# A change to a kernel

A Trainium2 kernel in Tile. Each change is traced through the code before it is run; then its result is given, and at the end why.

## The inputs

From the reference program:

~~~python
D_MODEL = 1024
BATCH = 1
SEQ = 1024
DEPTH = 1
DEC_BATCH = 8
DEC_SEQ = 4
PAST_LEN = 4096
PAGE_SIZE = 128
GROUP_WIDTH = D_MODEL // 2
MIX_WIDTH = 4 * GROUP_WIDTH
CONV_W = 4
GDN_HEADS = 4
GDN_DK = GROUP_WIDTH // GDN_HEADS
GDN_DV = GDN_DK
GDN_CHUNK = 64
SSD_HEADS = 8
SSD_P = GROUP_WIDTH // SSD_HEADS
SSD_GROUPS = 2
SSD_N = 64
SSD_CHUNK = 64
FOX_HEADS = 8
FOX_DH = GROUP_WIDTH // FOX_HEADS
FOX_BLOCK = 128
MEM_LEN = 256
MEM_HEADS = 4
MEM_DH = GROUP_WIDTH // MEM_HEADS
GDN_QKV = 3 * GROUP_WIDTH
SSD_XBC = GROUP_WIDTH + 2 * SSD_GROUPS * SSD_N
FOX_QKV = 3 * GROUP_WIDTH
IN_SPLITS = (GDN_QKV, GDN_HEADS, GDN_HEADS, GROUP_WIDTH,
             SSD_XBC, SSD_HEADS, GROUP_WIDTH,
             FOX_QKV, FOX_HEADS, GROUP_WIDTH,
             GROUP_WIDTH, GROUP_WIDTH)
N_IN = sum(IN_SPLITS)
DEEPNORM_ALPHA = (2 * DEPTH) ** 0.25
DEEPNORM_BETA = (8 * DEPTH) ** -0.25
EPS = 1e-6
NEG_BIG = -1e30
kernel_name = "hymba_gdn_ssd_fox_memory_deepnorm_step"
~~~

The reference program's inputs, by name, type and shape:

~~~text
x_prompt: float32 [1, 1024, 1024]
x_sample: float32 [8, 4, 1024]
state_gdn_conv: float32 [1, 8, 3, 1536]
state_gdn: float32 [1, 8, 4, 128, 128]
state_ssd_conv: float32 [1, 8, 3, 768]
state_ssd: float32 [1, 8, 8, 64, 64]
cache_fox_k: float32 [1, 320, 128, 8, 64]
cache_fox_v: float32 [1, 320, 128, 8, 64]
cache_fox_logf: float32 [1, 320, 128, 8]
cache_mem_k: float32 [1, 8, 256, 4, 128]
cache_mem_v: float32 [1, 8, 256, 4, 128]
page_table: int32 [8, 32]
mem_prompt: float32 [1, 256, 1024]
w_in: float32 [1, 1024, 6424]
gdn_conv_w: float32 [1, 4, 1536]
gdn_conv_b: float32 [1, 1536]
gdn_a_log: float32 [1, 4]
gdn_dt_bias: float32 [1, 4]
gdn_norm_w: float32 [1, 128]
ssd_conv_w: float32 [1, 4, 768]
ssd_conv_b: float32 [1, 768]
ssd_a_log: float32 [1, 8]
ssd_dt_bias: float32 [1, 8]
ssd_d: float32 [1, 8]
ssd_norm_w: float32 [1, 512]
fox_f_bias: float32 [1, 8]
w_mem_kv: float32 [1, 1024, 1024]
w_out: float32 [1, 2048, 1024]
ln_g: float32 [1, 1024]
ln_b: float32 [1, 1024]
~~~

## The kernel

This version passes the check below. Parts that the changes do not touch are left out, as marked.

~~~python
from contextlib import ExitStack, nullcontext
import numpy as np
import concourse.bacc as bacc
import concourse.bass as bass
import concourse.tile as tile
from concourse import mybir
from concourse.bass_utils import run_bass_kernel_spmd
F32 = mybir.dt.float32
F32R = mybir.dt.float32r
BF16 = mybir.dt.bfloat16
I32 = mybir.dt.int32
U32 = mybir.dt.uint32
# ... lines 13 to 17 left out
T = 1024
# ... lines 19 to 21 left out
KD = 8
JW = 352
# ... lines 24 to 34 left out
NM, NF = 2, 2
KC = 2
NA, NW = 2, 2
KO = (8, 0)
MARK = (0, 0, 1, 1, 2, 2, 3, 3, 4, 4)
_C = {}
def _const_packs():
# ... lines 42 to 51 left out
    sb = p // 4 == f // 4
# ... lines 53 to 107 left out
def run(gen):
    for _ in gen:
        pass
# ... lines 111 to 133 left out
def _bc(ap, n):
    s = list(ap.shape)
    return ap.unsqueeze(len(s)).to_broadcast(s + [n])
class K:
    def __init__(self, tc, I, O, ctx):
        self.tc, self.nc, self.I, self.O, self.ctx = tc, tc.nc, I, O, ctx
# ... lines 140 to 145 left out
    def c(self, name, rows=128):
        pk, a, b = _C[name]
        return self.C[pk][:rows, a:b]
    def load_const(self, pk, pool, eng=None):
# ... lines 150 to 152 left out
    def pool(self, name, bufs=1, space=None, ctx=None, side=None):
        kw = {"reuse_waits": "tile"} if space is None else {"space": space}
        if side:
            kw["side"] = side
        return (ctx or self.ctx).enter_context(self.tc.tile_pool(name=name, bufs=bufs, **kw))
    def g(self, name):
        pool, tag, bufs = self.bank[_TAG[name]]
        return pool.tile([128, 512], F32, tag=tag, name=name, bufs=bufs)
    def psum(self, name, ctx, side=None, **tags):
        kw = {"side": side} if side else {}
        pool = ctx.enter_context(self.tc.tile_pool(name=name, bufs=1, space=PSUM, reuse_waits="tile", **kw))
        for t, n in tags.items():
            self.bank[t] = (pool, t, n)
    def copy(self, out, in_, eng=None):
        if eng is None:
            eng = "sv"[self.n_evac % 2]
            self.n_evac += 1
        if eng == "s":
            self.nc.scalar.copy(out, in_)
        else:
            self.nc.vector.tensor_copy(out, in_)
    def tr(self, out, in_, n=128):
        self.nc.tensor.transpose(out, in_, self.c("ident", n)[:, :n])
    def setup(self):
# ... lines 177 to 184 left out
        self.pv = cp.tile([128, 95], F32, name="pv")
# ... lines 186 to 203 left out
        self.mixD = [d(f"mixD{g}", 128, 4, T) for g in range(4)]
# ... lines 205 to 217 left out
    def start(self, mem):
# ... lines 219 to 221 left out
        W, rows, P = [], [], [[self.g(f"i{3 * t + j}")[:, :JW] for j in range(3)] for t in range(2)]
# ... lines 223 to 225 left out
        for k in range(KD):
            r = self.row_tile("xr")[:, :TT]
            if k == 0:
                w0 = self.I["w_in"][_TILES["cq0"]]
                wr = self.row_tile("mrow")[:, :KD * 128].rearrange("p (k c) -> p k c", k=KD)
                W.append([self.mx.tile([128, KD, 128], F32R, tag="m" + p, name="m" + p, bufs=NM) for p in "hl"])
# ... lines 232 to 281 left out
        (eng or self.se).tensor_tensor(out=l, in0=r, in1=h.bitcast(F32), op=ALU.subtract)
# ... lines 283 to 299 left out
    def projt(self, name, evac, W=None):
# ... lines 301 to 314 left out
    def small(self):
# ... lines 316 to 326 left out
        bias = self.sv[:, 0:20]
# ... lines 328 to 358 left out
        mr = w.tile([128, 20], F32, tag="mr", name="mr", bufs=1)
# ... lines 360 to 366 left out
        gam = self.gam = cp.tile([128, 9, 20], F32, name="gam")
# ... lines 368 to 370 left out
        E = w.tile([128, 8, 8], F32, tag="E", name="E", bufs=1)
# ... lines 372 to 378 left out
        p2 = self.g("cs2")
# ... lines 380 to 415 left out
    def row(self, c, out, eng=None):
        return (eng or self.nc.sync).dma_start(out, self.gS[8 * c:8 * c + 8, :].rearrange("n t -> (n t)").unsqueeze(0).to_broadcast([128, T]))
    def fox_qk(self, which, hp, W=None, done=None):
# ... lines 419 to 460 left out
    def fox(self, hp, ended):
# ... lines 462 to 465 left out
        for h2 in range(2):
            hd = 2 * hp + h2
            a = slice(64 * h2, 64 * h2 + 64)
            q1, k1, k2 = (fx.tile([128, T], F32R, tag=n, name=n, bufs=2) for n in ("q1", "k1", "k2"))
# ... lines 470 to 482 left out
            for m in range(4):
                pair = (2 * m, 2 * m + 1)
                mns, Ss = {}, {}
                for qt in pair:
# ... lines 487 to 489 left out
                    for i, (c0, c1) in enumerate(ch):
# ... lines 491 to 494 left out
                        last = c1 == n
# ... lines 496 to 499 left out
                        nc.vector.tensor_tensor_reduce(out=S[:, :w], in0=p[:, :w], in1=cB[:, c0:c1], op0=ALU.add, op1=ALU.min,
                                                       scale=1.0, scalar=3e38, accum_out=mn[:, i:i + 1])
# ... lines 502 to 509 left out
                for i in range(len(ch)):
                    nb = {qt: min(4, qt + 1 - 4 * i) for qt in pair}
# ... lines 512 to 531 left out
                for half, qt in enumerate(pair):
# ... lines 533 to 536 left out
    def fox_norm(self, hp, g2, rs):
# ... lines 538 to 542 left out
        for a in range(2):
            p = self.g("fr")
            rr = fx.tile([128, 512], F32, tag="S", name="rr", bufs=4)
            nc.scalar.copy(rr.rearrange("p (b c) -> p b c", c=64), _bc(ri[:, 4 * a:4 * a + 4, :].rearrange("p b c -> p (b c)"), 64))
            for b in range(4):
                self.tr(p[:, b * 128:(b + 1) * 128], rr[:, b * 128:(b + 1) * 128])
            s = slice(512 * a, 512 * a + 512)
            nc.vector.tensor_tensor(out=g2[:, s], in0=p, in1=g2[:, s], op=ALU.mult)
            if a == 1:
                nc.scalar.dma_start(self.mixD[2][:, hp, :], g2)
            yield
    def decode(self):
# ... lines 555 to 563 left out
        self.tr(p[:8, :NS], self.gam[:NS, 8, 12:20], NS)
# ... lines 565 to 572 left out
        for gr in range(2):
            ix = dp.tile([128, 32], I32, tag="ix", name="ix", bufs=2)
            nc.scalar.dma_start(ix, I["pt"][4 * gr:4 * gr + 4, :].unsqueeze(1).to_broadcast([4, 32, 32]))
            nc.vector.tensor_scalar(out=ix, in0=ix, scalar1=8.0, scalar2=self.c("hcol"), op0=ALU.mult, op1=ALU.add)
            st = [None, None, None, dp.tile([128, 512], F32, name=f"Oacc{gr}")]
            for j in range(32):
# ... lines 579 to 581 left out
                cb = dp.tile([128, 128], F32, tag="cb", name="cb", bufs=3)
                nc.vector.tensor_tensor_scan(out=cb, data0=lf, data1=self.zcol.to_broadcast([128, 128]),
                                             initial=0.0 if j == 0 else st[2], op0=ALU.add, op1=ALU.add)
                st[2] = cb[:, 127:128]
                kv = [self.page(gr * 4 + b, j) for b in range(4)]
                self.decode_block(QD, gr, st, cb, 128, lambda hp, b: kv[b][:, hp * 128:(hp + 1) * 128], lambda b: kv[b][:, 512:1024])
                yield
            last = dp.tile([128, 1], F32, name=f"last{gr}")
            nc.vector.tensor_copy(last, st[2])
            cb = dp.tile([128, NS], F32, name=f"cnew{gr}")
            nc.vector.scalar_tensor_tensor(out=cb, in0=cn, scalar=last, in1=self.c(f"dnew{gr}"), op0=ALU.add, op1=ALU.add)
            state.append((st, cb))
        for gr in range(2):
            st, cb = state[gr]
            self.decode_block(QD, gr, st, cb, NS, lambda hp, b: self.ks[:, hp, :], lambda b: self.vs)
# ... lines 597 to 600 left out
            nc.vector.scalar_tensor_tensor(out=w.rearrange("p (h d) -> p h d", d=64), in0=w.rearrange("p (h d) -> p h d", d=64),
                                           scalar=r1, in1=_bc(self.c("dmask"), 64), op0=ALU.mult, op1=ALU.mult)
# ... lines 603 to 606 left out
            self.tr(p[:, 0:128], o2.rearrange("p a d -> p (a d)"))
            pv = p[:, 0:128].rearrange("p (b h t) -> p h b t", b=4, h=8)
            for hp in range(4):
                for h2 in range(2):
                    r = slice(64 * h2, 64 * h2 + 64)
                    c = slice(16 * gr, 16 * gr + 16)
                    nc.vector.tensor_tensor(out=self.ms[r, 8 + hp, c].rearrange("p (b t) -> p b t", t=4), in0=pv[r, 2 * hp + h2],
                                            in1=self.gs[r, 8 + hp, c].rearrange("p (b t) -> p b t", t=4), op=ALU.mult)
            yield
    def decode_block(self, QD, gr, st, cb, n, key, value):
# ... lines 617 to 625 left out
        nc.vector.tensor_tensor_reduce(out=S[:, 0:n], in0=ps[:, 0:n], in1=cb, op0=ALU.add, op1=ALU.min, scale=1.0, scalar=3e38,
                                       accum_out=mb[:, 0:1])
        if m is not None:
            nc.vector.tensor_tensor(out=mb[:, 0:1], in0=mb[:, 0:1], in1=m, op=ALU.min)
            nc.scalar.activation(out=mb[:, 1:2], in_=m, func=AF.Exp, scale=-1.0, bias=mb[:, 0:1])
        nc.scalar.activation(out=S[:, 0:n], in_=S[:, 0:n], func=AF.Exp, scale=-1.0, bias=mb[:, 0:1], accum_out=mb[:, 2:3])
# ... lines 632 to 635 left out
        self.tr(pt[:n, 0:128], S[:, 0:n])
        P = dp.tile([128, 128], F32, tag="dP", name="dP", bufs=3)
        nc.scalar.copy(P[:n], pt[:n, 0:128])
# ... lines 639 to 649 left out
        after = self.tc.issue_after(self.pages[-4].ins) if len(self.pages) >= 4 else nullcontext()
# ... lines 651 to 654 left out
    def mem(self):
# ... lines 656 to 659 left out
        for a in range(2):
# ... lines 661 to 663 left out
            nc.scalar.copy(h[:, k, :], r)
            nc.vector.tensor_tensor(out=l[:, k, :], in0=r, in1=h[:, k, :].bitcast(F32), op=ALU.subtract)
        W = [self.load_w(self.I["w_mem"][0], mem=True)]
        yield
        for i in range(8):
            if i < 7:
                W.append(self.load_w(self.I["w_mem"][i + 1], mem=True))
            t = mx.tile([128, 256], F32, tag="mt", name="mt", bufs=2)
            yield from self.proj_g(None, lambda j, o, ps: self.copy(t, ps), xh=h, xl=l, width=256, jw=256,
                                   W=W[i])
# ... lines 674 to 676 left out
            else:
                nc.scalar.dma_start(O["mvT"][:, i - 4, :], t)
                p = self.g("mv")
                for m in range(2):
                    self.tr(p[:, m * 128:(m + 1) * 128], t[:, m * 128:(m + 1) * 128])
                t = mx.tile([128, 256], F32, tag="mt", name="mvt", bufs=2)
                self.copy(t, p[:, 0:256])
# ... lines 684 to 695 left out
    def cross(self, h):
# ... lines 697 to 707 left out
        for a in range(2):
            PT = dm.tile([128, 2, 512], F32, tag="PT", name="PT", bufs=2)
            for b2 in range(2):
# ... lines 711 to 716 left out
                P = dm.tile([128, 512], F32, tag="P", name="P", bufs=2)
                for b in range(2):
                    n = 4 * a + 2 * b2 + b
                    s = slice(b * 256, (b + 1) * 256)
                    nc.scalar.activation(out=P[:, s], in_=p[:, s], func=AF.Exp, scale=-1.0, bias=mn[:, b:b + 1], accum_out=rs[:, n:n + 1])
                pT = self.g("cT")
                for m in range(2):
                    for b in range(2):
                        self.tr(pT[:, (2 * m + b) * 128:(2 * m + b + 1) * 128], P[:, b * 256 + m * 128:b * 256 + (m + 1) * 128])
                self.copy(PT[:, :, b2 * 256:(b2 + 1) * 256], pT.rearrange("p (m c) -> p m c", m=2))
# ... lines 727 to 734 left out
        for a in range(2):
            p = self.g("cr")
            for b in range(4):
                n = 4 * a + b
                self.tr(p[:, b * 128:(b + 1) * 128], rs[:, n:n + 1].to_broadcast([128, 128]))
            s = slice(512 * a, 512 * a + 512)
            nc.vector.tensor_tensor(out=g2[:, s], in0=p, in1=g2[:, s], op=ALU.mult)
        nc.scalar.dma_start(self.mixD[3][:, h, :], g2)
    def bexpand(self, pool, src, name, tag, eng, bufs=1):
# ... lines 744 to 746 left out
        for b in range(8):
            eng.tensor_copy(t[:, b, :, 4 * b:4 * b + 4], src[:, :, 4 * b:4 * b + 4])
        return t
    def cross_sample(self):
# ... lines 751 to 761 left out
        P = dm.tile([128, 512], F32, tag="P", name="xP", bufs=2)
        nc.vector.tensor_reduce(out=mn, in_=ps[:, 0:256], axis=AX.X, op=ALU.min)
        nc.scalar.activation(out=P[:, 0:256], in_=ps[:, 0:256], func=AF.Exp, scale=-1.0, bias=mn, accum_out=rs)
# ... lines 765 to 767 left out
        for m in range(2):
            self.tr(pT[:, m * 128:(m + 1) * 128], P[:, m * 128:(m + 1) * 128])
# ... lines 770 to 783 left out
        self.tr(p[:, 0:128], on)
        nc.vector.tensor_tensor(out=self.ms[:, 12:16, :], in0=p[:, 0:128].rearrange("p (h i) -> p h i", h=4), in1=self.gs[:, 12:16, :], op=ALU.mult)
    def conv(self, name, ct, sample, done):
# ... lines 787 to 791 left out
        def ev(j, o, ps):
            m = min(JW, T - o)
            self.copy(u[:, 3 + o:3 + o + m], ps[:, :m], "s")
            if m < JW:
                self.copy(us[:, :, 3:7], ps[:, m:].rearrange("p (b t) -> p b t", t=4), "s")
# ... lines 797 to 801 left out
        nc.scalar.activation(out=y, in_=u[:, 0:CWD], func=AF.Identity, scale=w[:, 0:1], bias=w[:, 4:5])
# ... lines 803 to 812 left out
    def gdn_chunks(self, h, q, k, v):
# ... lines 814 to 822 left out
        for n2 in range(4):
# ... lines 824 to 827 left out
            gB, E, ET = two("ggB"), two("gE"), two("gET")
            nc.scalar.dma_start(gB, self.gS[8 * h + 2 * n2:8 * h + 2 * n2 + 2, :].unsqueeze(0).to_broadcast([128, 2, 128]))
            nc.vector.tensor_tensor(out=E, in0=gB, in1=_bc(self.gam[:, c2, h], 128), op=ALU.subtract)
            nc.vector.tensor_scalar(out=ET, in0=E, scalar1=0.0, scalar2=None, op0=ALU.min)
            nc.vector.tensor_scalar(out=E, in0=E, scalar1=0.0, scalar2=None, op0=ALU.max)
            nc.scalar.activation(out=E, in_=E, func=AF.Exp, scale=-1.0)
            nc.scalar.activation(out=ET, in_=ET, func=AF.Exp)
            nc.gpsimd.tensor_tensor(out=E, in0=E, in1=self.c("mstrict").unsqueeze(1).to_broadcast([128, 2, 128]), op=ALU.mult)
            nc.gpsimd.tensor_tensor(out=ET, in0=ET, in1=self.c("mincl").unsqueeze(1).to_broadcast([128, 2, 128]), op=ALU.mult)
            nc.scalar.activation(out=gB, in_=gB, func=AF.Exp)
# ... lines 838 to 840 left out
            for b in range(2):
                s = slice((2 * n2 + b) * 128, (2 * n2 + b + 1) * 128)
                self.tr(p[:, b * 128:(b + 1) * 128], k[:, s])
                self.tr(p[:, 256 + b * 128:256 + (b + 1) * 128], v[:, s])
# ... lines 845 to 857 left out
            nc.vector.tensor_tensor(out=Kp, in0=kv[:, 0], in1=_bc(sc[:, 4, :], 128), op=ALU.mult)
            nc.vector.tensor_tensor(out=Kt, in0=kv[:, 0], in1=_bc(etl, 128), op=ALU.mult)
            for b in range(2):
                nc.scalar.activation(out=Vp[:, b, :], in_=kv[:, 1, b, :], func=AF.Copy, scale=sc[:, 2, b:b + 1])
# ... lines 862 to 864 left out
            for b in range(2):
                s = slice((2 * n2 + b) * 128, (2 * n2 + b + 1) * 128)
                for i, t in enumerate((q, k)):
                    nc.tensor.matmul(p[:, i * 256 + b * 128:i * 256 + (b + 1) * 128], lhsT=k[:, s], rhs=t[:, s], start=True, stop=True)
            for b in range(2):
                nc.vector.scalar_tensor_tensor(out=E[:, b, :], in0=p[:, 256 + b * 128:256 + (b + 1) * 128], scalar=sc[:, 3, b:b + 1],
                                               in1=E[:, b, :], op0=ALU.mult, op1=ALU.mult)
            nc.vector.tensor_tensor(out=ET, in0=p[:, 0:256].rearrange("p (b i) -> p b i", b=2), in1=ET, op=ALU.mult)
            nc.scalar.dma_start(D["A"][:, c2, :], E)
            nc.scalar.dma_start(D["QK"][:, c2, :], ET)
            yield
        L, X, W = (st.tile([64, 16, 16], F32, tag=f"g{n}", name=f"g{n}", bufs=1) for n in "LXW")
# ... lines 877 to 880 left out
        for i in range(1, 16):
            nc.vector.tensor_tensor(out=W[:, 0:i, 0:i], in0=L[:, i:i + 1, 0:i].to_broadcast([64, i, i]),
                                    in1=X[:, 0:i, 0:i].rearrange("p j k -> p k j"), op=ALU.mult)
            nc.vector.tensor_reduce(out=X[:, i, 0:i], in_=W[:, 0:i, 0:i], axis=AX.X, op=ALU.add, negate=True)
        nc.scalar.dma_start(self.dX[h], X)
        yield
    def gdn(self):
        nc, w = self.nc, {}
# ... lines 889 to 895 stand in the diff
        for i in range(8):
            nxt = {}
            solve = self.gdn_solve(i + 1, nxt) if i < 7 else iter(())
            for n, _ in enumerate(self.gdn_scan(i, w)):
                next(solve, None), next(solve, None)
                if n == 1 and i < 7:
                    self.gdn_loads(i + 1)
                yield
            run(solve)
# ... lines 905 to 919 left out
    def big(self, name, src=None, eng=None):
        t = self.ga.tile([128, 4, 128], F32, tag=name, name=name, bufs=NBIG.get(name, 1))
        if src is not None:
            (eng or self.nc.sync).dma_start(t, src)
        return t
    def gdn_solve(self, i, w):
# ... lines 926 to 928 left out
        eng = nc.gpsimd if i == 0 else nc.sync
# ... lines 930 to 935 left out
        A, DT = big("A", D["A"], eng), big("DT")
# ... lines 937 to 940 left out
        for q in Q:
            nc.vector.tensor_tensor(out=AL[q], in0=A[q, :, q], in1=self.c("low")[q].unsqueeze(1).to_broadcast([32, N, 32]), op=ALU.mult)
        p = self.g("lp")
        for n in range(N):
            for i, q in enumerate(Q):
                nc.tensor.matmul(p[q, n * 16:(n + 1) * 16], lhsT=AL[q, n, :], rhs=DT1[q, n, 16:32], start=True, stop=True, tile_position=(32 * i, 32 * i))
        nc.scalar.copy(fl(P1), p[:, 0:N * 16])
        yield
        p = self.g("lt")
        for n in range(N):
            for i, q in enumerate(Q):
                nc.tensor.matmul(p[q, n * 16:(n + 1) * 16], lhsT=D0[q, n, :], rhs=P1[q, n, :], start=True, stop=True, tile_position=(32 * i, 32 * i))
        nc.vector.tensor_tensor(out=DT1[:, :, 16:32], in0=DT1[:, :, 16:32], in1=p[:, 0:N * 16].rearrange("p (n c) -> p n c", n=N), op=ALU.subtract)
# ... lines 954 to 966 left out
        for i in (0, 2):
            nc.scalar.copy(fl(P3[Q[i]]), p[Q[i], 0:N * 32])
# ... lines 969 to 982 left out
        nc.scalar.copy(fl(P2), p[0:64, 0:N * 64])
# ... lines 984 to 989 left out
        Vp, Kp = big("Vp", D["Vp"], eng), big("Kp", D["Kp"], eng)
        w["wv"], w["wk"] = big("wv"), big("wkT")
        for name, e in (("wv", "v"), ("wk", "s")):
# ... lines 993 to 996 left out
            self.copy(fl(w[name]), p, e)
            yield
    def gdn_scan(self, i, w):
# ... lines 1000 to 1008 left out
        for n in range(N):
# ... lines 1010 to 1014 left out
            else:
                nc.tensor.matmul(p[:, 0:128], lhsT=wkT[:, n, :], rhs=S, start=True, stop=True)
                nc.vector.tensor_tensor(out=u, in0=wv[:, n, :], in1=p[:, 0:128], op=ALU.subtract)
# ... lines 1018 to 1033 left out
        nc.vector.tensor_tensor(out=wv, in0=wv, in1=_bc(r, 128), op=ALU.mult)
        p = self.g("sot")
        for n in range(N):
            self.tr(p[:, n * 128:(n + 1) * 128], wv[:, n, :])
        nc.vector.scalar_tensor_tensor(out=g2, in0=p, scalar=self.cw[:, 90:91], in1=g2, op0=ALU.mult, op1=ALU.mult)
        nc.scalar.dma_start(self.mixD[0][:, h, 512 * a:512 * a + 512], g2)
# ... lines 1040 to 1047 left out
    def gdn_sample(self):
# ... lines 1049 to 1053 left out
        for i, s in enumerate((self.beta, self.eg, self.etl, self.gam)):
# ... lines 1055 to 1058 left out
        nc.vector.tensor_tensor(out=t4, in0=p[:, 0:16].rearrange("p (a b) -> p a b", b=4),
                                in1=self.c("hmask").unsqueeze(1).to_broadcast([128, 4, 4]), op=ALU.mult)
# ... lines 1061 to 1063 left out
        for i, s in enumerate((qT, kT, vT)):
            self.tr(p[:, i * 128:(i + 1) * 128], s)
# ... lines 1066 to 1081 left out
        self.tr(p[:, 0:128], rw[:, 3:4].to_broadcast([128, 128]))
        E, ET, qd = sq("xE"), sq("xET"), sq("xqd")
        nc.vector.tensor_scalar(out=E, in0=p[:, 0:128], scalar1=rw[:, 3:4], scalar2=0.0, op0=ALU.subtract, op1=ALU.max)
        nc.vector.tensor_scalar(out=ET, in0=p[:, 0:128], scalar1=rw[:, 3:4], scalar2=0.0, op0=ALU.subtract, op1=ALU.min)
        nc.scalar.activation(out=E, in_=E, func=AF.Exp, scale=-1.0)
        nc.scalar.activation(out=ET, in_=ET, func=AF.Exp)
        nc.scalar.activation(out=j, in_=p[:, 0:128], func=AF.Exp)
        nc.vector.tensor_tensor(out=E, in0=E, in1=self.c("smstrict"), op=ALU.mult)
# ... lines 1090 to 1095 left out
        nc.vector.scalar_tensor_tensor(out=A, in0=p[:, 0:128], scalar=sc[:, 3:4], in1=E, op0=ALU.mult, op1=ALU.mult)
        nc.vector.tensor_tensor(out=QK, in0=p[:, 128:256], in1=ET, op=ALU.mult)
        p = self.g("xat")
        self.tr(p[:, 0:128], A)
        AT, IA, XT = sq("xAT"), sq("xIA"), sq("xXT")
        nc.vector.tensor_copy(AT, p[:, 0:128])
        nc.vector.tensor_tensor(out=IA, in0=self.c("ident"), in1=p[:, 0:128], op=ALU.subtract)
# ... lines 1103 to 1129 left out
        nc.vector.tensor_tensor(out=u, in0=wv, in1=p[:, 0:128], op=ALU.subtract)
# ... lines 1131 to 1134 left out
        nc.vector.tensor_tensor(out=uM, in0=u.unsqueeze(1).to_broadcast([128, 8, 128]), in1=_bc(self.c("bmask"), 128), op=ALU.mult)
        for h in range(4):
            nc.gpsimd.tensor_tensor(out=St[h], in0=St[h], in1=_bc(self.cdS[:, :, h], 128), op=ALU.mult)
        for h2 in (0, 2):
            for a in range(2):
                P = [self.g("xsu") for _ in range(2)]
# ... lines 1141 to 1155 left out
        self.tr(p[:, 0:128], on)
        nc.vector.scalar_tensor_tensor(out=self.ms[:, 0:4, :], in0=p[:, 0:128].rearrange("p (h i) -> p h i", h=4), scalar=self.cw[:, 90:91],
                                       in1=self.gs[:, 0:4, :], op0=ALU.mult, op1=ALU.mult)
    def ssd_finish(self, y, gate, rows):
        nc, sb = self.nc, self.sb2
        nc.vector.tensor_tensor(out=y, in0=y, in1=gate, op=ALU.mult)
        j = sb.tile([128, 512], BF16, tag="bj", name="bj", bufs=1)
        so = sb.tile([128, 1], F32, tag="bso", name="bso", bufs=2)
        nc.scalar.activation(out=j[:rows], in_=y, func=AF.Square, accum_out=so[:rows])
        r = sb.tile([128, 1], F32, tag="br", name="br", bufs=2)
        nc.vector.tensor_scalar(out=so[:rows], in0=so[:rows], scalar1=1.0 / 512, scalar2=4 * EPS, op0=ALU.mult, op1=ALU.add)
        nc.gpsimd.tensor_tensor(out=r[:rows], in0=so[:rows], in1=self.c("mhalf", rows)[:, 0:1], op=ALU.pow)
        nc.vector.tensor_scalar(out=y, in0=y, scalar1=r[:rows], scalar2=None, op0=ALU.mult)
    def ssd(self):
        nc, sb = self.nc, self.sb2
        h = sb.tile([128, 4, 64], F32, name="hst")
        nc.gpsimd.memset(h, 0.0)
        cd = sb.tile([128, 8, 4], F32, name="hcd")
# ... lines 1174 to 1182 stand in the diff
            s = slice(n * 128, (n + 1) * 128)
            E = sb.tile([128, 8, 128], F32, tag="bE", name="bE", bufs=2)
            nc.sync.dma_start(E, gam8[n, 4:12, :].unsqueeze(0).to_broadcast([128, 8, 128]))
            bx = sb.tile([128, 6, 128], F32, tag="bx", name="bx", bufs=2)
# ... lines 1187 to 1195 stand in the diff
            xdt = sb.tile([128, 8, 64], F32, tag="xdt", name="xdt", bufs=2)
            xtl = sb.tile([128, 8, 64], F32, tag="xtl", name="xtl", bufs=1)
# ... lines 1198 to 1219 stand in the diff
            Y = [self.g("by") for _ in range(2)]
            for k in range(4):
                for g in range(2):
                    q, c = 64 * (k % 2), 128 * (k // 2)
                    nc.tensor.matmul(Y[g][q:q + 64, c:c + 128], lhsT=xdt[:, 4 * g + k, :], rhs=E[:, 4 * g + k, :],
                                     start=(k < 2), stop=(n == 0 and k > 1), tile_position=(0, q))
            if n:
                for k in range(4):
                    for g in range(2):
                        q, c = 64 * (k % 2), 128 * (k // 2)
                        nc.tensor.matmul(Y[g][q:q + 64, c:c + 128], lhsT=h[G[g], k, :], rhs=Cg[G[g], k, :],
                                         start=False, stop=(k > 1), tile_position=(64 * g, q))
            y = sb.tile([128, 4, 128], F32, tag="by", name="by", bufs=2)
            for i in range(4):
                nc.vector.scalar_tensor_tensor(out=y[:, i, :], in0=bx[:, i, :], scalar=self.Dc[:, i:i + 1],
                                               in1=Y[i // 2][:, 128 * (i % 2):128 * (i % 2) + 128], op0=ALU.mult, op1=ALU.add)
            ph = self.g("bh")
            for g in range(2):
                nc.tensor.matmul(ph[G[g], 0:256], lhsT=bt[:, G[g]], rhs=xtl[:, 4 * g:4 * g + 4, :], start=True, stop=True, tile_position=(0, 64 * g))
            if n:
                nc.gpsimd.tensor_tensor(out=h, in0=h, in1=_bc(cd[:, n, :], 64), op=ALU.mult)
            nc.vector.tensor_tensor(out=h, in0=h, in1=ph[:, 0:256].rearrange("p (h c) -> p h c", h=4), op=ALU.add)
            nc.vector.tensor_tensor(out=y, in0=y, in1=gt, op=ALU.mult)
            j = sb.tile([128, 4, 128], F32, tag="bj", name="bj", bufs=1)
            nc.scalar.activation(out=j, in_=y, func=AF.Square)
            j2 = sb.tile([128, 128], F32, tag="bj2", name="bj2", bufs=1)
            nc.vector.tensor_reduce(out=j2, in_=j.rearrange("p i t -> p t i"), axis=AX.X, op=ALU.add)
            p = self.g("bq")
            nc.tensor.matmul(p[:, 0:1], lhsT=j2, rhs=self.c("one"), start=True, stop=True)
# ... lines 1249 to 1255 stand in the diff
    def ssd_sample(self):
        nc, sb = self.nc, self.sb2
        v3 = lambda t: t.rearrange("p (h c) -> p h c", h=8)
        xs = self.bs
        p = self.g("yt")
        for i in range(4):
            self.tr(p[:NS, i * 128:(i + 1) * 128], xs[:, i, :])
        R = slice(0, NS)
        xdt, xD, xtl = (sb.tile([128, 8, 64], F32, tag=t, name="s" + t, bufs=2 if t != "xtl" else 1) for t in ("xdt", "xD", "xtl"))
        nc.vector.tensor_tensor(out=xdt[R], in0=v3(p[:NS]), in1=_bc(self.dt[:NS, 8, :], 64), op=ALU.mult)
        nc.vector.tensor_tensor(out=xD[R], in0=v3(p[:NS]), in1=_bc(self.sv[:NS, 32:40], 64), op=ALU.mult)
        nc.vector.tensor_tensor(out=xtl[R], in0=xdt[R], in1=_bc(self.etl[:NS, 8, 4:12], 64), op=ALU.mult)
        cz = sb.tile([128, 2, NS], F32, name="scz")
        nc.vector.memset(cz, 0.0)
        for g in range(2):
            r = slice(64 * g, 64 * g + 64)
            nc.vector.tensor_copy(cz[r, g, :], xs[r, 5, :])
        CM = sb.tile([128, 8, 2, NS], F32, name="sCM")
# ... lines 1274 to 1279 left out
        self.tr(p[:NS, 0:128], xs[:, 4, :])
        nc.tensor.matmul(p[:NS, 128:192], lhsT=xs[:, 4, :], rhs=cz.rearrange("p g i -> p (g i)"), start=True, stop=True)
        BM = sb.tile([NS, 8, 128], F32, name="sBM")
        nc.vector.tensor_tensor(out=BM, in0=p[:NS, 0:128].unsqueeze(1).to_broadcast([NS, 8, 128]), in1=_bc(self.c("bmask", NS), 128), op=ALU.mult)
        cb = sb.tile([NS, 2, NS], F32, name="scb")
        nc.vector.tensor_tensor(out=cb, in0=p[:NS, 128:192].rearrange("p (g i) -> p g i", g=2),
                                in1=self.c("smincl", NS)[:, 0:NS].unsqueeze(1).to_broadcast([NS, 2, NS]), op=ALU.mult)
        p = self.g("yge")
        for hh in range(8):
            self.tr(p[:NS, hh * NS:(hh + 1) * NS], self.gam[:NS, 8, 4 + hh:5 + hh].to_broadcast([NS, NS]), NS)
        E = sb.tile([NS, 8, NS], F32, name="sE")
        nc.vector.tensor_tensor(out=E, in0=p[:NS, 0:256].rearrange("p (h i) -> p h i", h=8), in1=_bc(self.gam[:NS, 8, 4:12], NS), op=ALU.subtract)
        nc.vector.tensor_scalar(out=E, in0=E, scalar1=0.0, scalar2=None, op0=ALU.min)
        nc.scalar.activation(out=E, in_=E, func=AF.Exp)
        for g in range(2):
            nc.vector.tensor_tensor(out=E[:, 4 * g:4 * g + 4, :], in0=E[:, 4 * g:4 * g + 4, :], in1=cb[:, g:g + 1, :].to_broadcast([NS, 4, NS]), op=ALU.mult)
        py = self.g("yy")
        for hh in range(8):
            nc.tensor.matmul(py[:NS, hh * 64:(hh + 1) * 64], lhsT=E[:, hh, :], rhs=xdt[R, hh, :], start=True, stop=True)
        y = sb.tile([128, 8, 64], F32, tag="by", name="sy", bufs=2)
        nc.vector.tensor_tensor(out=y[R], in0=v3(py[:NS]), in1=xD[R], op=ALU.add)
        cd = sb.tile([128, 8, 4], F32, name="scd")
        for g in range(2):
            r = slice(64 * g, 64 * g + 64)
# ... lines 1304 to 1310 stand in the diff
                                 start=(b2 == 0 and b == 0), stop=(b2 == 3 and b == 1))
            pu = self.g("yu")
            for b in range(2):
                for g in range(2):
                    nc.tensor.matmul(pu[64 * g:64 * g + 64, b * 256:(b + 1) * 256], lhsT=BM[:, 2 * b2 + b, 64 * g:64 * g + 64],
                                     rhs=xtl[R, 4 * g:4 * g + 4, :].rearrange("p h c -> p (h c)"), start=True, stop=True, tile_position=(0, 64 * g))
            hv = hs.rearrange("p b (h c) -> p b h c", h=4)
            for b in range(2):
                nc.vector.tensor_tensor(out=hv[:, b], in0=hv[:, b], in1=_bc(cd[:, 2 * b2 + b, :], 64), op=ALU.mult)
            hf = hs.rearrange("p b c -> p (b c)")
            nc.vector.tensor_tensor(out=hf, in0=hf, in1=pu, op=ALU.add)
            nc.scalar.dma_start(self.O["sss"][:, 2 * b2:2 * b2 + 2, :], hs)
        t = sb.tile([128, 8, 64], F32, tag="xD", name="syt", bufs=2)
        for g in range(2):
            q = slice(4 * g, 4 * g + 4)
            nc.vector.tensor_tensor(out=t[R, q, :], in0=pi[NS * g:NS * g + NS, 0:256].rearrange("p (h c) -> p h c", h=4), in1=_bc(self.eg[:NS, 8, 4 + 4 * g:8 + 4 * g], 64), op=ALU.mult)
        nc.vector.tensor_tensor(out=y[R], in0=y[R], in1=t[R], op=ALU.add)
        yf = y[R].rearrange("p h c -> p (h c)")
        p = self.g("ygs")
        for i in range(4):
            self.tr(p[:NS, i * 128:(i + 1) * 128], self.gs[:, 4 + i, :])
        self.ssd_finish(yf, p[:NS], NS)
        p = self.g("yo")
# ... lines 1334 to 1349 stand in the diff
        nc = self.nc
        if first:
            self.accs = self.ow.tile([128, 1024], F32, name="accs")
        for a in range(2):
            s = slice(512 * a, 512 * a + 512)
            p = self.g("op")
            for k in range(4):
                q = 32 * k
                nc.tensor.matmul(p[q:q + 32, :], lhsT=self.ms[:, k0 + k, :], rhs=W[k][1][:, s], start=True, stop=True, tile_position=(0, q))
            if first:
                nc.scalar.copy(self.accs[:, s], p)
            else:
                nc.vector.tensor_tensor(out=self.accs[:, s], in0=self.accs[:, s], in1=p, op=ALU.add)
    def residual(self, n):
# ... lines 1364 to 1371 stand in the diff
    def out(self, k0, k1, W, first=False, last=False, pre=()):
        nc, I, O, op = self.nc, self.I, self.O, self.op
        g, kn, q0 = k0 // 4, k1 - k0, k0 % 4
        if last:
            lg, lb = (self.op2.tile([128, 1024], F32, name=n) for n in ("lg", "lb"))
            nc.scalar.dma_start(lg, I["lng"].to_broadcast([128, 1024]))
# ... lines 1378 to 1384 stand in the diff
                mh, ml = pre.pop(0) if pre else self.mixed(k0, k1, n)
            if first and n >= NA:
                self.residual(n)
            if last:
                st = op.tile([128, 2, 6], F32, tag="st", name="st", bufs=2)
            for a in range(2):
                s = slice(512 * a, 512 * a + 512)
                p = self.g("op")
                if n < 8:
                    for k in range(kn):
                        for q, (l, w) in enumerate(((mh, 0), (mh, 1), (ml, 0))):
                            nc.tensor.matmul(p[:m], lhsT=l[:, k, :], rhs=W[k][0][:, w, s], start=(k == 0 and q == 0), stop=(k == kn - 1 and q == 2))
# ... lines 1397 to 1402 left out
                if last:
                    nc.vector.bn_stats(out=st[:m, a, :], in_=acc[:, s])
            if last:
# ... lines 1406 to 1412 left out
                if n == 7:
                    for s in S:
                        nc.vector.scalar_tensor_tensor(out=acc[:, s], in0=acc[:, s], scalar=mv[:, 0:1], in1=lg[:, s], op0=ALU.subtract, op1=ALU.mult)
# ... lines 1416 to 1418 left out
                else:
                    nc.vector.scalar_tensor_tensor(out=r[:m, 0:1], in0=mv[:m, 0:1], scalar=-1.0, in1=r[:m, 1:2], op0=ALU.mult, op1=ALU.mult)
                    for s in S:
                        nc.scalar.activation(out=acc[:, s], in_=acc[:, s], func=AF.Identity, scale=r[:m, 1:2], bias=r[:m, 0:1])
# ... lines 1423 to 1426 left out
    def projections(self):
# ... lines 1428 to 1432 left out
        for h in range(4):
            rows = []
            for i, n in enumerate(("aq", "ak", "av")):
# ... lines 1436 to 1442 left out
    def projections_b(self, i0, i1):
        for i in range(i0, i1):
            if self.marks and i > i0:
                self.behind = self.marks[MARK[i - i0]]
            if i < 6:
                yield from self.conv(f"bx{i}", 12 + i, self.bs[:, i, :], lambda t: self.nc.scalar.dma_start(self.bD[i], t))
# ... lines 1449 to 1453 left out
    def run(self):
        nc = self.nc
        self.nrow, self.npg, self.nwo, self.nwr, self.nwh = 7, 10, 4, 1, 2
        R = lambda name, cx: self.pool(name, ctx=cx, side="right")
        cr, cl = ExitStack(), ExitStack()
        with ExitStack() as self.ctx_x:
# ... lines 1460 to 1463 left out
            with ExitStack() as cw, ExitStack() as cp1:
                self.wp = self.pool("w", ctx=cw)
                self.st = self.pool("stage", ctx=cw)
                self.psum("pst", cw, pt=2)
                self.psum("psd", cp1, "right", dA=1, dT=1, dO=2)
                with ExitStack() as cx:
# ... lines 1470 to 1480 left out
                    run(mem)
                with ExitStack() as cd:
                    self.dp = R("dec", cd)
                    self.pt = self.dp.tile([1, 256], I32, name="pt")
                    nc.scalar.dma_start(self.pt, self.I["pt"].rearrange("b j -> (b j)").unsqueeze(0))
# ... lines 1486 to 1492 left out
                    run(proj)
            self.wp = self.pool("w2", ctx=self.ctx_x)
            self.st = self.pool("stage2", ctx=self.ctx_x)
# ... lines 1496 to 1507 left out
            def foxes():
# ... lines 1509 to 1511 left out
                run(ended)
            fox, gdn = foxes(), self.gdn()
            next(gdn)
            weave((fox, 64), (gdn, 37))
            run(fox), run(gdn)
            run(self.projections_b(NB, 10))
# ... lines 1518 to 1523 stand in the diff
                    run(self.cross(h))
            W = self.out_w(12, 16)
            pre = [self.mixed(12, 16, n) for n in range(2)]
            cr.close()
            self.psum("psr", cl, "right", op=3, s1=3)
            self.op = R("outp", cl)
# ... lines 1530 to 1535 stand in the diff
                    self.dm = self.pool("crsm", ctx=cy)
                    self.cross_sample()
                with ExitStack() as cy:
                    self.ga = self.pool("gdns", ctx=cy)
                    self.load_const("A", self.ga, nc.sync)
                    self.gdn_sample()
                with ExitStack() as cy:
                    self.sb2, sb2 = self.pool("ssds", ctx=cy), self.sb2
# ... lines 1544 to 1560 stand in the diff
    "sgs": (128, 4, 8, 128), "sss": (128, 8, 256),
}
def _layout(inp):
    f = lambda n: np.asarray(inp[n])
    w_in = f("w_in")[0]
    a = {}
    x = np.concatenate([f("x_prompt")[0], f("x_sample").reshape(NS, 1024)], 0)
# ... lines 1568 to 1593 left out
def kernel(**inputs):
    arrays = _layout(inputs)
    nc = bacc.Bacc("TRN2", target_bir_lowering=False, num_devices=1)
    I = {k: nc.dram_tensor("in_" + k, v.shape, mybir.dt.from_np(v.dtype), kind="ExternalInput").ap() for k, v in arrays.items()}
    O = {k: nc.dram_tensor("out_" + k, s, F32, kind="ExternalOutput").ap() for k, s in _OUTS.items()}
    with tile.TileContext(nc, schedule_with_timeline_sim=True) as tc, ExitStack() as ctx:
        K(tc, I, O, ctx).run()
# ... lines 1601 to 1608 left out
    return tuple(np.ascontiguousarray(t) for t in (
# ... lines 1610 to 1618 left out
~~~

## The check

Each version is built for the chip and then run in the instruction-level simulator with its race detector on. The run must end, and the outputs must be finite and agree with the reference within bounds. A version can fail by a data race, a semaphore race, a deadlock, NaN or inf, wrong values, a read of memory that it has not written, or a refusal by the build. The simulator fills memory that was never written with NaN and refuses most reads of bytes that still belong to an earlier tile. Tile gives a tile its slot at its first write; tiles of one tag take their slots in the order in which the code first writes them, while other ready work may be reordered; a deadlock over slots is found when the kernel is built.

## Change 1, to the kernel above

~~~diff
--- before.py
+++ after.py
@@ -889,7 +889,7 @@
         self.scan = self.g("su")
         self.D1z = [self.ga.tile([128, 4, 32], F32, name=f"D1z{i}") for i in range(2)]
         for t in self.D1z:
-            nc.vector.memset(t, 0.0)
+            nc.gpsimd.memset(t, 0.0)
         self.gdn_inv(0)
         run(self.gdn_solve(0, w))
         self.gdn_loads(0)
@@ -1174,9 +1174,6 @@
         G = [slice(64 * g, 64 * g + 64) for g in range(2)]
         for g in range(2):
             nc.gpsimd.tensor_copy(cd[G[g]], self.cdP[G[g], :, 4 + 4 * g:8 + 4 * g])
-        Cz = [sb.tile([128, 2, 128], F32, name=f"Cz{i}") for i in range(2)]
-        for c in Cz:
-            nc.gpsimd.memset(c, 0.0)
         gam8 = self.gS.rearrange("(c n) t -> n c t", n=8)
         v3 = lambda t: t.rearrange("p (h c) -> p h c", h=8)
         for n in range(8):
@@ -1187,9 +1184,6 @@
             nc.sync.dma_start(bx, self.bD[:, :, s].rearrange("i p t -> p i t"))
             gt = sb.tile([128, 4, 128], F32, tag="bgl", name="bgl", bufs=2)
             nc.sync.dma_start(gt, self.gbD[:, :, s].rearrange("i p t -> p i t"))
-            cz = Cz[n % 2]
-            for g in range(2):
-                nc.gpsimd.tensor_copy(cz[G[g], g, :], bx[G[g], 5, :])
             p = self.g("bt")
             for i in range(4):
                 self.tr(p[:, i * 128:(i + 1) * 128], bx[:, i, :])
@@ -1198,22 +1192,22 @@
             nc.vector.tensor_tensor(out=xdt, in0=v3(p), in1=_bc(self.dt[:, n, :], 64), op=ALU.mult)
             nc.gpsimd.tensor_tensor(out=xtl, in0=xdt, in1=_bc(self.etl[:, n, 4:12], 64), op=ALU.mult)
             p = self.g("bb")
-            self.tr(p[:, 0:128], bx[:, 4, :])
-            nc.tensor.matmul(p[:, 128:384], lhsT=bx[:, 4, :], rhs=cz, start=True, stop=True)
+            p2 = self.g("bb")
+            for g, o in enumerate((p[:, 128:256], p2[:, 0:128])):
+                nc.tensor.matmul(o, lhsT=bx[G[g], 4, :], rhs=bx[G[g], 5, :], start=True, stop=True)
             bt = sb.tile([128, 128], F32, tag="bt", name="bt", bufs=2)
             nc.scalar.copy(bt, p[:, 0:128])
             cb = sb.tile([128, 2, 128], F32, tag="cb", name="cb", bufs=2)
-            nc.vector.tensor_tensor(out=cb, in0=p[:, 128:384].rearrange("p (g i) -> p g i", g=2),
-                                    in1=self.c("mincl").unsqueeze(1).to_broadcast([128, 2, 128]), op=ALU.mult)
+            for g, o in enumerate((p[:, 128:256], p2[:, 0:128])):
+                nc.vector.tensor_tensor(out=cb[:, g, :], in0=o, in1=self.c("mincl"), op=ALU.mult)
             if n:
                 Cg = sb.tile([128, 4, 128], F32, tag="Cg", name="Cg", bufs=1)
                 for g in range(2):
                     nc.scalar.activation(out=Cg[G[g]], in_=E[G[g], 4 * g:4 * g + 4, :], func=AF.Exp)
                 nc.gpsimd.tensor_tensor(out=Cg, in0=Cg, in1=bx[:, 5:6, :].to_broadcast([128, 4, 128]), op=ALU.mult)
             for hh in range(8):
-                nc.vector.tensor_scalar(out=E[:, hh, :], in0=E[:, hh, :], scalar1=self.gam[:, n, 4 + hh:5 + hh], scalar2=0.0,
-                                        op0=ALU.subtract, op1=ALU.min)
-            nc.scalar.activation(out=E, in_=E, func=AF.Exp)
+                nc.scalar.activation(out=E[:, hh, :], in_=E[:, hh, :], func=AF.Relu, scale=-1.0, bias=self.gam[:, n, 4 + hh:5 + hh])
+            nc.scalar.activation(out=E, in_=E, func=AF.Exp, scale=-1.0)
             for g in range(2):
                 nc.gpsimd.tensor_tensor(out=E[:, 4 * g:4 * g + 4, :], in0=E[:, 4 * g:4 * g + 4, :],
                                         in1=cb[:, g:g + 1, :].to_broadcast([128, 4, 128]), op=ALU.mult)
@@ -1249,7 +1243,6 @@
             r = sb.tile([128, 1], F32, tag="bso", name="bso", bufs=2)
             nc.vector.tensor_scalar(out=r, in0=p[:, 0:1], scalar1=1.0 / 512, scalar2=4 * EPS, op0=ALU.mult, op1=ALU.add)
             nc.gpsimd.tensor_tensor(out=self.rsB[:, n:n + 1], in0=r, in1=self.c("mhalf")[:, 0:1], op=ALU.pow)
-            nc.vector.tensor_tensor(out=y, in0=y, in1=_bc(self.pv[:, 91:95], 128), op=ALU.mult)
             nc.scalar.dma_start(self.mixD[1][:, :, s], y)
             yield
         nc.scalar.dma_start(self.O["pss"].rearrange("g s h c -> (g s) h c"), h)
@@ -1304,7 +1297,7 @@
             nc.vector.tensor_copy(cd[r], self.cdS[r, :, 4 + 4 * g:8 + 4 * g])
         pi = self.g("yi")
         for b2 in range(4):
-            hs = sb.tile([128, 2, 256], F32, tag="shs", name="shs", bufs=2)
+            hs = sb.tile([128, 2, 256], F32, tag="shs", name="shs", bufs=4)
             nc.sync.dma_start(hs, self.I["sst"][:, 2 * b2:2 * b2 + 2, :])
             for b in range(2):
                 nc.tensor.matmul(pi[:2 * NS, 0:256], lhsT=CM[:, 2 * b2 + b].rearrange("p g i -> p (g i)"), rhs=hs[:, b, :],
@@ -1334,16 +1327,21 @@
         for i in range(4):
             self.tr(p[:, i * NS:(i + 1) * NS], yf[:, i * 128:(i + 1) * 128], NS)
         nc.vector.tensor_tensor(out=self.ms[:, 4:8, :], in0=p[:, 0:128].rearrange("p (e i) -> p e i", e=4), in1=_bc(self.pv[:, 91:95], NS), op=ALU.mult)
-    def out_w(self, k0, k1):
+    def out_w(self, k0, k1, pool=None):
         nc, ow = self.nc, self.ow
         W = []
         for k in range(k0, k1):
-            w = ow.tile([128, 2, 1024], F32R, tag="wo", name="wo", bufs=self.nwo)
+            w = (pool or ow).tile([128, 2, 1024], F32R, tag="wo", name="wo", bufs=self.nwo)
             r = ow.tile([128, 1024], F32, tag="wq", name="wq", bufs=4)
             with self.tc.issue_after(self.res[min(NW, len(self.res)) - 1].ins) if self.res else nullcontext():
                 nc.sync.dma_start(r, self.I["w_out"][k])
-            nc.scalar.copy(w[:, 0, :], r)
-            nc.vector.tensor_tensor(out=w[:, 1, :], in0=r, in1=w[:, 0, :].bitcast(F32), op=ALU.subtract)
+            if k0 == 4:
+                f = self.pv[:, 87 + k:88 + k]
+                nc.scalar.activation(out=w[:, 0, :], in_=r, func=AF.Identity, scale=f)
+                nc.vector.scalar_tensor_tensor(out=w[:, 1, :], in0=r, scalar=f, in1=w[:, 0, :].bitcast(F32), op0=ALU.mult, op1=ALU.subtract)
+            else:
+                nc.scalar.copy(w[:, 0, :], r)
+                nc.vector.tensor_tensor(out=w[:, 1, :], in0=r, in1=w[:, 0, :].bitcast(F32), op=ALU.subtract)
             W.append((w, r))
         return W
     def out_s(self, k0, W, first=False):
@@ -1364,8 +1362,9 @@
         self.res.append(self.nc.sync.dma_start(self.acc[:, n, :], self.I["x"][n * 128:(n + 1) * 128, :]))
     def mixed(self, k0, k1, n):
         nc, kn, q0 = self.nc, k1 - k0, k0 % 4
-        raw, mh, ml = (self.ow.tile([128, kn, 128], d, tag=t, name=t, bufs=2) for t, d in (("mr", F32), ("mh", F32R), ("ml", F32R)))
-        nc.sync.dma_start(raw, self.mixD[k0 // 4][:, q0:q0 + kn, n * 128:(n + 1) * 128])
+        pool, nb, eng = self.mixp
+        raw, mh, ml = (pool.tile([128, kn, 128], d, tag=t, name=t, bufs=nb) for t, d in (("mr", F32), ("mh", F32R), ("ml", F32R)))
+        eng.dma_start(raw, self.mixD[k0 // 4][:, q0:q0 + kn, n * 128:(n + 1) * 128])
         nc.scalar.copy(mh, raw)
         nc.gpsimd.tensor_tensor(out=ml, in0=raw, in1=mh.bitcast(F32), op=ALU.subtract)
         return mh, ml
@@ -1378,7 +1377,7 @@
             nc.scalar.dma_start(lb, I["lnb"].to_broadcast([128, 1024]))
             xs = self.op2.tile([NS, 1024], F32, name="xs")
             nc.scalar.dma_start(xs, I["x"][T:TT, :])
-        for n in ((8,) if last else ()) + tuple(range(8)):
+        for n in (0, 8, 1, 2, 3, 4, 5, 6, 7) if last else range(8):
             m = 128 if n < 8 else NS
             acc = self.acc[:, n, :] if n < 8 else xs
             if n < 8:
@@ -1518,6 +1517,7 @@
         with cl:
             self.psum("pss", cl, s2=2)
             self.ow = self.pool("outw", ctx=cl)
+            self.mixp = self.ow, 2, nc.sync
             with ExitStack() as cc:
                 self.dm = self.pool("crs", ctx=cc)
                 for h in range(4):
@@ -1530,6 +1530,7 @@
             self.acc = self.op.tile([128, 8, 1024], F32, name="acc")
             for n in range(NA):
                 self.residual(n)
+            self.mixp = self.op, 3, nc.gpsimd
             with ExitStack() as cx:
                 self.sb2 = R("ssd", cx)
                 with ExitStack() as cy:
@@ -1544,17 +1545,20 @@
                     self.load_const("A", self.sb2, nc.sync)
                     self.ssd_sample()
                     self.sb2 = sb2
+                ow2 = self.pool("outw2", ctx=cl)
                 run(self.ssd())
                 self.out_s(12, W, first=True)
+                V = self.out_w(KO[0], KO[0] + 4, ow2)
                 run(self.out(12, 16, W, first=True, pre=pre))
-                for k in KO:
-                    W = self.out_w(k, k + 4)
-                    self.out_s(k, W)
-                    run(self.out(k, k + 4, W))
+                self.out_s(KO[0], V)
+                W = self.out_w(KO[1], KO[1] + 4)
+                run(self.out(KO[0], KO[0] + 4, V))
+                self.out_s(KO[1], W)
+                V = self.out_w(4, 8, ow2)
+                run(self.out(KO[1], KO[1] + 4, W))
             self.op2 = self.pool("outl", ctx=cl)
-            W = self.out_w(4, 8)
-            self.out_s(4, W)
-            run(self.out(4, 8, W, last=True))
+            self.out_s(4, V)
+            run(self.out(4, 8, V, last=True))
 _OUTS = {
     "yp": (1024, 1024), "ys": (32, 1024), "pco": (128, 18, 3), "sco": (128, 18, 8, 3), "pgs": (128, 4, 128), "pss": (2, 64, 4, 64),
     "kT": (128, 4, TT), "vT": (128, 4, TT), "logf": (128, 9, 8), "mkT": (128, 4, 256), "mvT": (128, 4, 256),
~~~

### Trace

1. The hunks in order:
- gdn: the memset of `D1z` moves from `nc.vector` to `nc.gpsimd`.
- ssd preamble: the two `Cz` tiles and their memsets go.
- ssd loop: `cz` and its two copies go.
- ssd loop, C·B part: the transpose into `p[:, 0:128]` and the matmul into `p[:, 128:384]` go. A second tile `p2 = self.g("bb")` and two K=64 matmuls come in. `cb` is made by two multiplies, and the decay becomes Relu then Exp.
- ssd tail: the multiply by `self.pv[:, 91:95]` goes.
- ssd_sample: `shs` goes from 2 to 4 slots.
- out_w: a `pool` argument, and a per-partition factor when `k0 == 4`.
- mixed: the pool, slot count and DMA queue come from `self.mixp`.
- out: the last pass runs 0, 8, 1 to 7.
- run: `mixp` is set twice, `outw2` is added, and the weight loads are reordered over `V` and `W`.

2. `D1z`: `nc.gpsimd.memset(t, 0.0)` on a `[128, 4, 32]` F32 tile of `self.ga`. This is SBUF, which GpSimd may write. Tile orders later accesses by semaphore. Closed.

3. `Cz` removal. Did any remaining printed line read `cz` in `ssd`? Its only reader was `rhs=cz` in the removed matmul. The `cz` of `ssd_sample` is its own tile, `scz`. The new pair contracts partitions 0 to 63 for g = 0 and 64 to 127 for g = 1. The zero padding did the same by multiplying the other group's rows by zero, so the arithmetic agrees.

4. The two new matmuls. Operands `bx[G[g], 4, :]` and `bx[G[g], 5, :]` start at partition 0 or 64 alike, with output `[128, 128]`. Could the two row tiles collide in one PSUM bank? The Trainium skill's PSUM page says that different row tiles may not access one bank at once. The outputs lie in `p` and `p2`, two `[128, 512]` F32 tiles of 2 KiB per partition, hence two banks. The collision closes on `p2 = self.g("bb")`.

5. Who writes each part of `p` that is read afterwards? In trip n = 0:
- write: `p[:, 128:256]`, by the matmul with g = 0.
- write: `p2[:, 0:128]`, by the matmul with g = 1.
- read: `nc.scalar.copy(bt, p[:, 0:128])`.
- read: `cb[:, 0, :]` from `p[:, 128:256]` and `cb[:, 1, :]` from `p2[:, 0:128]`.
The two `cb` reads are covered. The read for `bt` is columns 0 to 127 of `p`, bytes 0 to 511 of its bank. The former writer was `self.tr(p[:, 0:128], bx[:, 4, :])`, a minus line with no plus counterpart.

6. Can another line supply those columns? The hunk is contiguous from `p = self.g("bb")` to the copy. Its header says 22 lines before and 22 after, and the printed lines count to 22 and 22, so nothing is hidden between. The matmul of g = 0 writes only columns 128 to 255. The name `p` was rebound from the `bt` tile to the new `bb` tile before these lines, so the x transposes do not lie there either. `p[:, 0:128]` therefore has no writer under this tile, in any trip.

7. What is found there? The tile gets its slot at the matmul into columns 128 to 255. Columns 0 to 127 keep either bytes of the tile that used that bank before or the initial NaN fill. The first is refused as an earlier tile's bytes, the second is a read of unwritten memory. The same holds at n = 3 and n = 7, where the bank has certainly had earlier users. Downstream, `bt` feeds `lhsT=bt[:, G[g]]` into `ph`, then `h`, then `O["pss"]`, but the refused read comes before.

8. The decay. The old form was exp(min(E − gam, 0)). The new one is Relu(gam − E), then Exp with `scale=-1.0`, giving exp(−max(gam − E, 0)), the same value. The bias is a `[128, 1]` F32 slice, which ScalarE takes. `Cg` reads `E` in code before the in-place Relu, and Tile keeps that write after read. Closed.

9. The norm weight. `ssd` stores `y` without `pv[:, 91:95]`, and `out_w` for k = 4 to 7 uses `pv[:, 87 + k:88 + k]`, columns 91 to 94, matching i = 0 to 3. Row p of weight tile 4+i is multiplied by the factor of row p of `y[:, i, :]`, so the product is unchanged. Are the sample rows scaled twice? `ssd_sample` still scales `ms[:, 4:8, :]`, and `out_s` uses `W[k][1]`, the raw `r`, so they are scaled once. The low part is r·f − high, which keeps the split.

10. Slots of `wo` and `wq`. `nwo` is 4. `W` (12 to 15) sits in `outw` and `V` (8 to 11) in `outw2`. The next `W` (0 to 3) is written after `out(12, 16, W)` in code, and the next `V` (4 to 7) after `out(KO[0], ...)`. `wq` has 4 slots in `outw`. Each `out_s` stands in code before the next `out_w`: `out_s(12)` before `V`, `out_s(8)` before `W`, `out_s(0)` before the last `V`. No slot waits on a later user.

11. `mixed`. The two `pre` tiles use `outw` with 2 slots, since `mixp` is first set to `self.ow`. Later tiles use `self.op` with 3. The load on `nc.gpsimd` is a plain F32 copy from DRAM, legal on the software queue, and Tile orders it behind the stores to `mixD`.

12. Order 0, 8, 1 to 7 in the last pass: the n = 8 trip uses `xs`, loaded before the loop, and the accumulated sample rows, whose `out_s(4, V)` stands earlier. The left-out lines of that trip are not shown.

13. Space. `shs` grows by two slots of 2 KiB per partition and `outw2` adds 32 KiB. The total cannot be formed, because many tiles are in left-out lines, so no finding rests on it.

14. Weighing: the one certain fault is the `bt` copy reading `p[:, 0:128]`, which lost its only writer. It is met in the first trip of `ssd` on every schedule, before any wrong value could reach an output. The space question stays unformed and is only possible. The forecast is a refused read of memory that this tile never wrote.

Verdict before the run: it reads memory that it has not written, or goes out of bounds (chance of passing: 3 in 100).

### Result

The version read memory that it had not written, or went out of bounds.

~~~text
RuntimeError: Attempt to read data for psum tensor bb_16345 (id: 796) accessed memory that's potentially conflicting with
  - fs_14602 (line 160, 
~~~

## Trying a fix

Steps 5 to 7 found this fault. `bb_16345` (id 796) is a `bb` tile; the conflicting `fs_14602` was allocated at line 160, `return pool.tile(...)` in `g`, where the message is cut. A repair must write `p[:, 0:128]` with B transposed before `bt` copies it.

~~~diff
--- before.py
+++ after.py
@@ -1193,4 +1193,5 @@
             nc.gpsimd.tensor_tensor(out=xtl, in0=xdt, in1=_bc(self.etl[:, n, 4:12], 64), op=ALU.mult)
             p = self.g("bb")
+            self.tr(p[:, 0:128], bx[:, 4, :])
             p2 = self.g("bb")
             for g, o in enumerate((p[:, 128:256], p2[:, 0:128])):
~~~

The transpose fills columns 0 to 127 and the first matmul fills 128 to 255, so every column read from `p` has a writer; `p2` still keeps the second row tile in its own bank. Neither write accumulates, so clearing the bank's bits loses nothing. No tile or slot is added. What remains is a fault that the early refusal hid, for example in the left-out lines of the last pass. Chance of passing: 87 in 100.

The patched version passed the check.

The run confirms the repair under the simulator's check; the patched version was not run on a chip. The patch cures the fault: the copy into `bt` reads columns that this tile has had written. It takes back one removed line, so the transpose stays in each trip, and adds no other order. The reordered loads, the new slots and `mixp` passed together with it, and none was tested alone.

## Why change 1 failed

The deciding rule is the check's: most reads of bytes that still belong to an earlier tile are refused, the copy into `bt` among them, and a write to other columns of the new tile does not make them its own. Before the change, the transpose and the 256-column matmul together wrote every column of `p` that was read.

A chip would be harmed too (not run). The Trainium skill's PSUM page says that bytes a matmul does not write keep their old data, so `bt`, then `h` and `O["pss"]`, would be computed from stale contents without an error.

The trace in hindsight. The forecast was right, and by the real cause. Step 5 decided it by pairing each read of `p` with a writer, and step 6 excluded hidden lines by recounting the hunk. Step 7 left two sources open, an earlier tile's bytes or the NaN fill; the message settles it as an earlier tile. Its remark that later trips certainly meet earlier users holds even without the left-out `_TAG`: the open tags `s2`, `op` and `s1` have 2 + 3 + 3 = 8 slots, all the banks there are, so no tag has more than three, and six `bb` tiles come before n = 3. The verdict does not need it. Step 12 rested on left-out lines. Step 13 formed no total and named only part of the growth: `mixed` in `self.op` adds three tags of three 2 KiB slots, 18 KiB. The patched version keeps that growth and passed, which settles the space doubt.

To carry over. When a change removes a write to part of a tile, such as a transpose or matmul into some columns of a PSUM tile, list every range still read from that tile and find its writer under the same tile.
